# A change to a kernel

A Trainium2 kernel in raw Bass. Each change is traced through the code before it is run; then its result is given, and at the end why.

## The inputs

From the reference program:

~~~python
D_MODEL = 1024
BATCH = 1
SEQ = 256
DEPTH = 4
N_MIXERS = 3
EPS = 1e-6
N_NORMS = 6
D_FF = 2816
CONV_W = 3
ATT_HEADS = 16
ATT_HD = 64
DILATION_PAIRS = ((128, 1), (512, 4), (2048, 16))
N_GROUPS = len(DILATION_PAIRS)
ATT_BLOCK = 128
ROPE_THETA = 500000.0
ROT_DIM = ATT_HD // 4
ML_HEADS = 4
ML_DQK = 128
ML_DV = D_MODEL // ML_HEADS
ML_CHUNK = 64
ML_PROJ = 2 * ML_HEADS * ML_DQK + 2 * ML_HEADS * ML_DV + 2 * ML_HEADS
N_CONV_LAYERS = (DEPTH + 2) // 3
N_ATTN_LAYERS = (DEPTH + 1) // 3
N_MLSTM_LAYERS = DEPTH // 3
kernel_name = "hybrid_conv_dilattn_mlstm_macaron"
_drawn_inputs = setup_inputs
def setup_inputs(seed: int = 0) -> dict:
    key = jax.random.key(seed)
    ks = jax.random.split(key, 18)
    D = D_MODEL
    def w(k, shape, fan_in):
        return jax.random.normal(k, shape, jnp.float32) * fan_in ** -0.5
    return {
        "x": jax.random.normal(ks[0], (BATCH, SEQ, D), jnp.float32),
        "norm_g": 1.0 + 0.05 * jax.random.normal(ks[1], (DEPTH, N_NORMS, D), jnp.float32),
        "ffn1_wg": w(ks[2], (DEPTH, D, D_FF), D),
        "ffn1_wu": w(ks[3], (DEPTH, D, D_FF), D),
        "ffn1_wd": w(ks[4], (DEPTH, D_FF, D), D_FF),
        "ffn2_wg": w(ks[5], (DEPTH, D, D_FF), D),
        "ffn2_wu": w(ks[6], (DEPTH, D, D_FF), D),
        "ffn2_wd": w(ks[7], (DEPTH, D_FF, D), D_FF),
        "conv_w_in": w(ks[8], (N_CONV_LAYERS, D, 3 * D), D),
        "conv_k": w(ks[9], (N_CONV_LAYERS, CONV_W, D), CONV_W),
        "conv_w_out": w(ks[10], (N_CONV_LAYERS, D, D), D),
        "attn_w_in": w(ks[11], (N_ATTN_LAYERS, D, N_GROUPS * 3 * ATT_HEADS * ATT_HD), D),
        "attn_w_out": w(ks[12], (N_ATTN_LAYERS, ATT_HEADS * ATT_HD, D), ATT_HEADS * ATT_HD),
        "mlstm_w_in": w(ks[13], (N_MLSTM_LAYERS, D, ML_PROJ), D),
        "mlstm_b_i": 0.01 * jax.random.normal(ks[14], (N_MLSTM_LAYERS, ML_HEADS), jnp.float32),
        "mlstm_b_f": jnp.linspace(3.0, 6.0, ML_HEADS, dtype=jnp.float32)[None, :]
                     + 0.01 * jax.random.normal(ks[15], (N_MLSTM_LAYERS, ML_HEADS), jnp.float32),
        "mlstm_w_out": w(ks[16], (N_MLSTM_LAYERS, ML_HEADS * ML_DV, D), ML_HEADS * ML_DV),
    }
def setup_inputs(seed=0):
    import zlib
    import numpy as np
    out = dict(_drawn_inputs(seed))
    spreads = {}
    factors = {'mlstm_b_i': 56.402}
    for name, (base, spread) in spreads.items():
        noise = np.random.default_rng([zlib.crc32(name.encode()), seed]).standard_normal(out[name].shape)
        drawn = base * np.exp(spread * noise) if base else spread * noise
        out[name] = __import__('jax').numpy.asarray(drawn.astype(out[name].dtype))
    for name, factor in factors.items():
        out[name] = (out[name] * factor).astype(out[name].dtype)
    return out
~~~

## The kernel

This version passes the check below. Parts that the changes do not touch are left out, as marked.

~~~python
from contextlib import ExitStack
import concourse.bass as bass
from concourse import mybir
F32 = mybir.dt.float32
F32R = mybir.dt.float32r
ALU = mybir.AluOpType
ACT = mybir.ActivationFunctionType
P = 128
D = 1024
SEQ = 256
TILES = SEQ // P
DEPTH = 4
D_FF = 2816
EPS = 1e-6
KD = D // P
CHUNK = 256
CHUNKS = D_FF // CHUNK
FT = CHUNK // P
BLOCKS = D_FF // P
EARLY = 4
PIECE = 2048
RAW = 3
RING = 6
CONV_W = 3
CONV_STEPS = D // 256
GROUPS = ((128, 1), (512, 4), (2048, 16))
NG = len(GROUPS)
HD = 64
ROT = HD // 4
QUARTERS = 4
QH = 4
QP = 3 * NG
NH = 4
DQK = 128
# ... lines 35 to 41 stand in the diff
ATT_PIECES = QUARTERS * QP + OUT_PIECES
ML_PIECES = 12 + OUT_PIECES
LAYER_KINDS = ("conv", "att", "ml", "conv")
KINDS = [k for mixer in LAYER_KINDS for k in ("ffn", mixer, "ffn")]
COUNT = {"ffn": FFN_PIECES, "conv": CONV_PIECES, "att": ATT_PIECES, "ml": ML_PIECES}
BASE = [sum(COUNT[k] for k in KINDS[:n]) for n in range(len(KINDS) + 1)]
# ... lines 48 to 58 stand in the diff
    return {4: 4, 5: 6}.get(i, i + i // 2 - 1) if i < BLOCKS - 2 else 3 * CHUNKS - 5 + i - (BLOCKS - 2)
def down_piece(c):
    return {0: 5, CHUNKS - 3: 3 * CHUNKS - 3, CHUNKS - 2: 3 * CHUNKS - 2, CHUNKS - 1: 3 * CHUNKS - 1}.get(c, 3 * c + 4)
def build(nc, x_in, gains, stream, gate_w, gate_b, conv_k, ident_in, rope_in, att_mask_in, ml_mask_in,
          tri_in, out):
    with ExitStack() as ctx:
        def sb(name, shape, dt=F32):
            return ctx.enter_context(nc.sbuf_tensor(name, shape, dt))
        def sem(name):
            return ctx.enter_context(nc.semaphore(name))
        ps = ctx.enter_context(nc.psum_tensor("ps", [P, 8, 512], F32))
        raw = sb("raw", [P, RAW, PIECE])
# ... lines 71 to 73 left out
        xn = sb("xn", [P, TILES, D])
        gain = sb("gain", [P, 2, D])
# ... lines 76 to 81 left out
        xT_high = sb("xT_high", [P, KD, SEQ], F32R)
        xT_low = sb("xT_low", [P, KD, SEQ], F32R)
        ident = sb("ident", [P, P])
        region = sb("region", [P, REGION])
        used = [0]
        def from_region(shape, dt=F32):
            n = 1
            for s in shape:
                n *= s
            a = region[:, used[0]:used[0] + n]
            used[0] += n
            assert used[0] <= REGION, used[0]
            if dt is not F32:
                a = a.bitcast(dt)
            if len(shape) == 2:
                a = a.rearrange("p (a b) -> p a b", a=shape[0])
            if len(shape) == 3:
                a = a.rearrange("p (a b c) -> p a b c", a=shape[0], b=shape[1])
            return a
# ... lines 101 to 105 left out
        ones = sb("ones", [P, P])
        gw_raw = sb("gw_raw", [P, KD, 2 * NH])
        gw_high = sb("gw_high", [P, KD, 2 * NH], F32R)
        gw_low = sb("gw_low", [P, KD, 2 * NH], F32R)
        gate_bias = sb("gate_bias", [P, 2 * NH])
        oT_hi = sb("oT_hi", [P, KD, SEQ], F32R)
        oT_lo = sb("oT_lo", [P, KD, SEQ], F32R)
        silu = from_region([2, SEQ])
        h = from_region([2, SEQ])
        x_landed = [sem(f"x_landed{t}") for t in range(TILES)]
        ident_landed = sem("ident_landed")
        loaded = sem("loaded")
        raw_landed = [sem(f"raw_landed{n}") for n in range(RAW)]
        piece_high = sem("piece_high")
        piece_split = sem("piece_split")
        piece_used = sem("piece_used")
# ... lines 122 to 133 left out
        gain_landed = sem("gain_landed")
# ... lines 135 to 142 left out
        oT_split = sem("oT_split")
        c_copied = sem("c_copied")
        pads_zeroed = sem("pads_zeroed")
        cu_ready = sem("cu_ready")
        conv_tile0 = sem("conv_tile0")
        token_copied = sem("token_copied")
# ... lines 149 to 165 left out
        pT_done = sem("pT_done")
# ... lines 167 to 173 stand in the diff
        lf_ready = sem("lf_ready")
# ... lines 175 to 178 left out
        ml_max_ready = sem("ml_max_ready")
# ... lines 180 to 182 left out
        ml_copied = sem("ml_copied")
        ml_scores = sem("ml_scores")
        a_ready = sem("a_ready")
        den_step = sem("den_step")
        aT_in_psum = sem("aT_in_psum")
        aT_done = sem("aT_done")
        num_ready = sem("num_ready")
# ... lines 190 to 194 left out
        c_sb = from_region([2, SEQ])
        cu = from_region([2, SEQ + 2])
        z = from_region([2, SEQ])
        c_tok, cu_tok, b_tok = (from_region([TILES, 256]) for _ in range(3))
# ... lines 199 to 212 left out
# ... lines 213 to 219 stand in the diff
        exp_f = from_region([TILES, NH])
        ln_f = from_region([TILES, NH])
# ... lines 222 to 235 stand in the diff
# ... lines 236 to 242 left out
        def conv_no(sub):
            return KINDS[:sub].count("conv")
        OT = {"ffn": 0, "conv": CONV_STEPS, "att": 2 * QUARTERS, "ml": NH}
        def ot_before(sub):
            return sum(OT[k] for k in KINDS[:sub])
# ... lines 248 to 264 left out
# ... lines 265 to 273 stand in the diff
            sp.dma_start(att_mask[:, :, :], att_mask_in).then_inc(loaded, 16)
            sp.dma_start(ml_mask[:, :], ml_mask_in).then_inc(loaded, 16)
            sp.dma_start(tri[:, :], tri_in).then_inc(loaded, 16)
            sp.dma_start(gw_raw[:, :, :], gate_w).then_inc(loaded, 16)
            sp.dma_start(gate_bias[:, :], gate_b.partition_broadcast(P)).then_inc(loaded, 16)
            with sp.Fori(1, PIECES // RAW) as turn:
                for n in range(RAW):
                    sp.wait_ge(piece_split, RAW * turn + n - RAW + 1)
# ... lines 282 to 290 left out
        def _(pe):
            def products(acc, lh, ll, rh, rl, start, stop):
                nc.tensor.matmul(acc, lh, rh, start=start, stop=False)
                nc.tensor.matmul(acc, lh, rl, start=False, stop=False)
                return nc.tensor.matmul(acc, ll, rh, start=False, stop=stop)
            def weights_ready(p):
                pe.wait_ge(piece_split, p + 1)
# ... lines 298 to 310 left out
            def ffn(sub):
# ... lines 312 to 396 left out
                for t in range(TILES):
                    for c in range(CHUNKS - 3, CHUNKS):
                        if t == 0:
                            pe.wait_ge(hT_split, s0 + splits_up_to(FT * c + 1))
# ... lines 401 to 415 stand in the diff
                    if t == 0:
                        last.then_inc(y_ready, 1)
            def features_first(slot, bank):
                for j in range(2):
                    for k in range(KD):
                        cols = slice(k * 256 + j * P, k * 256 + (j + 1) * P)
                        last = products(ps[:, bank, j * SEQ:(j + 1) * SEQ], w_high[:, slot, cols],
                                        w_low[:, slot, cols], xT_high[:, k, :], xT_low[:, k, :],
                                        k == 0, k == KD - 1)
                return last
            def tokens_first(slot, acc, t):
                for k in range(KD):
                    tok, cols = slice(t * P, (t + 1) * P), slice(k * 256, (k + 1) * 256)
                    last = products(acc, xT_high[:, k, tok], xT_low[:, k, tok], w_high[:, slot, cols],
                                    w_low[:, slot, cols], k == 0, k == KD - 1)
                return last
            def conv(sub):
                w0 = w_of(sub)
                for t in range(TILES):
                    transpose_x(sub, t)
# ... lines 436 to 450 stand in the diff
                            for e, rows in enumerate((cu_tok, b_tok)):
                                for j in range(2):
                                    for t in range(TILES):
# ... lines 454 to 459 stand in the diff
# ... lines 460 to 546 left out
            def mlstm(sub):
                w0 = w_of(sub)
# ... lines 549 to 576 stand in the diff
                    if n >= 2:
                        pe.wait_ge(aT_done, n - 1)
                    for j in range(3):
                        last = nc.tensor.transpose(ps[:, 4 + n % 2, j * P:(j + 1) * P], a[:, n % 2, j * P:(j + 1) * P],
                                                   ident[:, :])
# ... lines 582 to 641 stand in the diff
                act.wait_ge(raw_landed[p % RAW], 16 * (p // RAW + 1) + 32 * turn)
                if p >= RING:
                    act.wait_ge(piece_used, p - RING + 1 + RING * turn)
                nc.scalar.activation(w_high[:, p % RING, :], raw[:, p % RAW, :], ACT.Copy).then_inc(piece_high, 1)
# ... lines 646 to 653 left out
            def square_x(joint, t):
                if joint:
                    act.wait_ge(x_updated, TILES * (joint - 1) + t + 1)
                else:
# ... lines 658 to 665 stand in the diff
                                         ACT.Copy).then_inc(xT_high_done, 1)
            def silu_of(sub, i, turn=0):
                if i < EARLY and early(i)[1] == 0:
                    act.wait_ge(gu_ready, 2 * ffn_no(sub) + early(i)[0] + 1)
                else:
                    p = early_piece(early(i)[0]) + 1 if i < EARLY else block_piece(i)
                    act.wait_ge(piece_used, w_of(sub) + p + 1 + RING * turn)
# ... lines 673 to 682 left out
            def joint_part(joint):
# ... lines 684 to 688 left out
                if joint == SUBLAYERS:
                    square_y(joint, 1)
# ... lines 691 to 699 stand in the diff
                    high(w0 + 3)
# ... lines 701 to 752 left out
            def conv(sub):
                w0, n0 = w_of(sub), CONV_STEPS * conv_no(sub)
                def copy_token_rows(t, part, to):
                    if t == 0:
# ... lines 757 to 763 stand in the diff
                copy_token_rows(0, 0, c_tok)
# ... lines 765 to 770 left out
                for s in range(1, CONV_STEPS):
                    p = w0 + 3 * s
# ... lines 773 to 779 stand in the diff
                    if s == 1:
                        o_high(0)
                    high(p + 7)
                    o_high(s)
            def attention(sub):
                w0 = w_of(sub)
                with act.Fori(0, QUARTERS // 2) as turn:
                    for qs in range(2):
                        quarter = 2 * turn + qs
                        head0, part0 = QH * quarter, NG * QH * quarter
                        def copy_out(i, t):
                            if t == 0:
                                act.wait_ge(proj_ready, QP * quarter + i + 1)
                            else:
                                act.wait_ge(piece_used, w0 + QP * qs + i + 1 + 3 * RING * turn)
                            if i >= QK:
                                to, bank = v[:, i - QK, t, :], ((0, 1), (7, 0), (1, 0))[i - QK][t]
                            else:
                                to, bank = qk[:, i % 2, t, :], 2 + (2 * i + t) % 3
                            nc.scalar.activation(to, ps[:, bank, 0:256], ACT.Copy).then_inc(proj_copied, 1)
# ... lines 800 to 818 left out
                        def o_high(j):
                            act.wait_ge(o_ready, 2 * quarter + j + 1)
                            nc.scalar.activation(oT_hi[:, bass.ds(2 * quarter + j, 1), :].rearrange("p a b -> p (a b)"),
                                                 ps[:, O_BANK[j], 0:SEQ], ACT.Copy).then_inc(oT_high_done, 1)
# ... lines 823 to 843 left out
                        o_high(1)
            def mlstm(sub):
# ... lines 846 to 867 stand in the diff
                    act.wait_ge(ml_max_ready, 1)
                    if n == 0:
                        act.wait_ge(ml_floor_sum, 1)
                        nc.scalar.activation(floor_e, floor_in, ACT.Exp).then_inc(ml_floor, 1)
                    nc.scalar.activation(decay[:, n % 2, 0:P], masked_row(n, 0), ACT.Exp, bias=neg_m[:, n, 0:1])
                    nc.scalar.activation(decay[:, n % 2, P:3 * P], masked_row(n, 1), ACT.Exp,
# ... lines 874 to 903 stand in the diff
                if kind != "ffn":
                    high(w_of(sub) + 4)
# ... lines 906 to 910 left out
        def _(dve):
            nc.vector.memset(minus_half[:, :], -0.5).then_inc(consts_set, 1)
            nc.vector.memset(ones[:, :], 1.0).then_inc(consts_set, 1)
            def low(p, turn=0):
                if p >= PIECES:
                    return
                dve.wait_ge(piece_high, p + 1 + RING * turn)
                nc.vector.tensor_tensor(w_low[:, p % RING, :], raw[:, p % RAW, :], w_high[:, p % RING, :],
                                        ALU.subtract).then_inc(piece_split, 1)
            def update_x(joint, t):
# ... lines 921 to 927 left out
                scale = 0.5 if KINDS[joint - 1] == "ffn" else 1.0
                nc.vector.scalar_tensor_tensor(out=x[:, t, :], in0=xn[:, t, :], scalar=scale, in1=x[:, t, :],
                                               op0=ALU.mult, op1=ALU.add).then_inc(x_updated, 1)
            def pre_norm(joint, t):
                dve.wait_ge(x_rstd, TILES * joint + t + 1)
                if joint == 0:
# ... lines 934 to 941 stand in the diff
                                            ps[:, xT_bank(joint, t, b), :].rearrange("p (k c) -> p k c", k=4),
                                            xT_high[:, 4 * b:4 * b + 4, cols], ALU.subtract).then_inc(xT_split, 1)
# ... lines 944 to 958 left out
            def joint_part(joint):
                w0 = w_of(joint)
                if joint:
                    update_x(joint, 0)
                    if not after_ffn(joint):
                        low(w0 + 2)
# ... lines 965 to 972 stand in the diff
# ... lines 973 to 1023 left out
            def conv(sub):
                w0, layer = w_of(sub), conv_no(sub)
                n0, o0 = CONV_STEPS * layer, ot_before(sub)
# ... lines 1027 to 1029 left out
                for t in range(TILES):
                    dve.wait_ge(token_copied, 4 * layer + 2 * t + 1)
                    if t == 0:
# ... lines 1033 to 1044 stand in the diff
                        nc.vector.tensor_copy(cu[:, :, 2:SEQ + 2], ps[:, T_BANK, :].rearrange("p (j c) -> p j c", j=2))\
                            .then_inc(cu_ready, 1)
                    else:
                        low(p + 5)
                        dve.wait_ge(c_copied, (CONV_STEPS - 1) * layer + s)
                        dve.wait_ge(piece_used, p + 2)
# ... lines 1051 to 1122 left out
                        def o_low(j):
                            dve.wait_ge(oT_high_done, o0 + 2 * quarter + j + 1)
                            at = bass.ds(2 * quarter + j, 1)
                            nc.vector.tensor_tensor(oT_lo[:, at, :].rearrange("p a b -> p (a b)"),
                                                    ps[:, O_BANK[j], 0:SEQ],
                                                    oT_hi[:, at, :].rearrange("p a b -> p (a b)"),
                                                    ALU.subtract).then_inc(oT_split, 1)
# ... lines 1130 to 1141 left out
            def mlstm(sub):
                w0, o0 = w_of(sub), ot_before(sub)
# ... lines 1144 to 1150 stand in the diff
                step.then_inc(gate_step, 1)
# ... lines 1152 to 1155 left out
                nc.vector.tensor_tensor(neg_abs, forget, neg_f, ALU.min).then_inc(gate_step, 1)
# ... lines 1157 to 1164 stand in the diff
                nc.vector.tensor_tensor(r_col, gates[:, :, 0:NH], cum, ALU.subtract).then_inc(gate_step, 1)
                dve.wait_ge(gate_step, 5)
                for n in range(NH):
                    if n >= 2:
                        dve.wait_ge(rows_in_psum, n - 1)
                    for t in range(TILES):
# ... lines 1171 to 1181 stand in the diff
                                                          ALU.add, ALU.max, rmax[:, n, 1:2])
                last.then_inc(ml_masked, 1)
                dve.wait_ge(ml_masked, 1)
                nc.vector.tensor_scalar(neg_m, rmax, 0.0, -1.0, ALU.max, ALU.mult).then_inc(ml_max_ready, 1)
                dve.wait_ge(ml_max_ready, 1)
                nc.vector.tensor_tensor(floor_in, neg_m, cum.rearrange("p t n -> p n t"), ALU.subtract)\
                    .then_inc(ml_floor_sum, 1)
                def a_of(n):
                    dve.wait_ge(ml_scores, n + 1)
                    dve.wait_ge(decay_ready, n + 1)
# ... lines 1192 to 1198 stand in the diff
                    dve.wait_ge(a_ready, n + 1)
# ... lines 1200 to 1206 left out
                    dve.wait_ge(den_step, 4 * n + 3)
# ... lines 1208 to 1214 stand in the diff
                    for t in range(TILES):
                        nc.vector.scalar_tensor_tensor(out=mh[:, n % 2, t, :], in0=ps[:, 6 + n % 2, t * DV:(t + 1) * DV],
                                                       scalar=mrden[:, n, t:t + 1], in1=mog[:, n, t, :], op0=ALU.mult,
                                                       op1=ALU.mult).then_inc(mh_scaled, 1)
# ... lines 1219 to 1235 stand in the diff
# ... lines 1236 to 1261 left out
def lay_out(inputs):
    import numpy as np
    w = {k: np.asarray(v) for k, v in inputs.items()}
    stream = np.empty((PIECES, P, PIECE), np.float32)
    def columns(m, c, n):
# ... lines 1267 to 1273 stand in the diff
# ... lines 1274 to 1291 left out
        elif kind == "att":
            for quarter in range(QUARTERS):
                for i, third in enumerate([3 * g + e for g in range(NG) for e in range(2)] + [3 * g + 2 for g in range(NG)]):
# ... lines 1295 to 1302 stand in the diff
    conv_k = np.ascontiguousarray(w["conv_k"].reshape(2, CONV_W, KD, P).transpose(3, 0, 1, 2))
# ... lines 1304 to 1330 left out
~~~

## The check

Each version is built for the chip and then run in the instruction-level simulator with its race detector on. The run must end, and the outputs must be finite and agree with the reference within bounds. A version can fail by a data race, a semaphore race, a deadlock, NaN or inf, wrong values, a read of memory that it has not written, or a refusal by the build. The simulator fills memory that was never written with NaN and refuses most reads of bytes that still belong to an earlier tile.

## Change 1, to the kernel above

~~~diff
--- before.py
+++ after.py
@@ -35,7 +35,7 @@
 DV = D // NH
 NEG = -1e30
 MASK_LOW = -3e38
-REGION = 8900
+REGION = 9900
 FFN_PIECES = 3 * CHUNKS
 OUT_PIECES = 4
 CONV_PIECES = 3 * CONV_STEPS + OUT_PIECES
@@ -48,11 +48,12 @@
 PIECES = BASE[-1]
 SUBLAYERS = len(KINDS)
 QK = 2 * NG
+ML_ORDER = (8, 9, 10, 0, 1, 2, 3, 4, 5, 6, 7, 11)
 GU_BANK = 0
 T_BANK = 2
 Y_BANK = 4
 O_BANK = (1, 0)
-CONV_BANKS = ((4, 5, 0), (1, 6, 7))
+FIRST_BANKS = ((4, 5, 0), (1, 6, 7))
 def early_piece(c):
     return 2 * c
 def block_piece(i):
@@ -167,7 +168,10 @@
         o_ready = sem("o_ready")
         gw_high_done = sem("gw_high_done")
         gw_split = sem("gw_split")
+        ml_tile0 = sem("ml_tile0")
         gates_in_psum = sem("gates_in_psum")
+        gT_copied = sem("gT_copied")
+        gates_turned = sem("gates_turned")
         gate_step = sem("gate_step")
         gate_exp = sem("gate_exp")
         gate_ln = sem("gate_ln")
@@ -213,7 +217,8 @@
         mqT = from_region([NH, SEQ])
         mkT = from_region([NH, SEQ])
         mv = from_region([NH, TILES, DV])
-        mog = region[:, 0:2 * NH * SEQ].rearrange("p (a b c) -> p a b c", a=NH, b=TILES)
+        mog = from_region([NH, TILES, DV])
+        gT = from_region([SEQ])
         gates = from_region([TILES, 2 * NH])
         neg_f = from_region([TILES, NH])
         neg_abs = from_region([TILES, NH])
@@ -222,14 +227,14 @@
         lf = from_region([TILES, NH])
         cum = from_region([TILES, NH])
         r_col = from_region([TILES, NH])
-        diag = from_region([2, TILES * P])
+        diag = xn[:, :, 3 * TILES * P:4 * TILES * P]
         decay = from_region([2, 3 * P])
         rmax = from_region([NH, TILES])
         neg_m = from_region([NH, TILES])
         floor_in = from_region([NH, TILES])
         floor_e = from_region([NH, TILES])
         a = from_region([2, 3 * P])
-        aT = from_region([NH, 3 * P])
+        aT = from_region([2, 3 * P])
         mden = from_region([NH, TILES])
         neg_den = from_region([NH, TILES])
         abs_den = from_region([NH, TILES])
@@ -265,9 +270,10 @@
         block = ctx.enter_context(nc.Block())
         @block.sync
         def _(sp):
-            for t in range(TILES):
-                sp.dma_start(x[:, t, :], x_in[t * P:(t + 1) * P, :]).then_inc(x_landed[t], 16)
-            for n in range(RAW):
+            sp.dma_start(x[:, 0, :], x_in[0:P, :]).then_inc(x_landed[0], 16)
+            sp.dma_start(raw[:, 0, :], stream[0]).then_inc(raw_landed[0], 16)
+            sp.dma_start(x[:, 1, :], x_in[P:2 * P, :]).then_inc(x_landed[1], 16)
+            for n in range(1, RAW):
                 sp.dma_start(raw[:, n, :], stream[n]).then_inc(raw_landed[n], 16)
             sp.dma_start(conv_kT[:, :, :, :], conv_k).then_inc(loaded, 16)
             sp.dma_start(rope[:, :, :, :], rope_in).then_inc(loaded, 16)
@@ -401,15 +407,16 @@
                         down(c, w0 + down_piece(c), t)
             def project_out(sub):
                 p0 = w_of(sub + 1) - OUT_PIECES
-                pe.wait_ge(oT_split, ot_before(sub + 1))
                 for t in range(TILES):
                     tok = slice(t * P, (t + 1) * P)
                     for q in range(OUT_PIECES):
                         slot = (p0 + q) % RING
                         weights_ready(p0 + q)
+                        if t == 0 and q % 2 == 0:
+                            pe.wait_ge(oT_split, ot_before(sub) + OT[KINDS[sub]] * (q // 2 + 1) // 2)
                         for k4 in range(4):
-                            k, cols = 4 * (q % 2) + k4, slice(k4 * 512, (k4 + 1) * 512)
-                            last = products(ps[:, Y_BANK + 2 * t + q // 2, :], oT_hi[:, k, tok], oT_lo[:, k, tok],
+                            k, cols = 4 * (q // 2) + k4, slice(k4 * 512, (k4 + 1) * 512)
+                            last = products(ps[:, Y_BANK + 2 * t + q % 2, :], oT_hi[:, k, tok], oT_lo[:, k, tok],
                                             w_high[:, slot, cols], w_low[:, slot, cols], k == 0, k == KD - 1)
                         if t == 1:
                             last.then_inc(piece_used, 1)
@@ -436,15 +443,15 @@
                     x_ready(sub, t)
                     for part in range(3):
                         weights_ready(w0 + part)
-                        last = tokens_first((w0 + part) % RING, ps[:, CONV_BANKS[t][part], 0:256], t)
+                        last = tokens_first((w0 + part) % RING, ps[:, FIRST_BANKS[t][part], 0:256], t)
                         last.then_inc(conv_tile0 if t == 0 else piece_used, 1)
                 for s in range(1, CONV_STEPS):
                     for part in range(3):
                         p = w0 + 3 * s + part
                         if p == w0 + 3:
-                            pe.wait_ge(token_copied, 4 * conv_no(sub) + 1)
+                            pe.wait_ge(token_copied, 4 * conv_no(sub) + 3)
                         weights_ready(p)
-                        features_first(p % RING, CONV_BANKS[(s + 1) % 2][part]).then_inc(piece_used, 1)
+                        features_first(p % RING, FIRST_BANKS[s % 2][part]).then_inc(piece_used, 1)
                         if p == w0 + 3:
                             pe.wait_ge(token_copied, 4 * conv_no(sub) + 4)
                             pe.wait_ge(token_cu_ready, 2 * conv_no(sub) + 2)
@@ -454,6 +461,7 @@
                                         last = nc.tensor.transpose(ps[:, T_BANK + e, j * SEQ + t * P:j * SEQ + (t + 1) * P],
                                                                    rows[:, t, j * P:(j + 1) * P], ident[:, :])
                             last.then_inc(step0_in_psum, 1)
+                pe.wait_ge(cu_ready, CONV_STEPS * (conv_no(sub) + 1) - 1)
                 project_out(sub)
             def attention(sub):
                 w0 = w_of(sub)
@@ -549,28 +557,34 @@
                 for t in range(TILES):
                     transpose_x(sub, t)
                     x_ready(sub, t)
+                    for i in range(3):
+                        weights_ready(w0 + i)
+                        last = tokens_first((w0 + i) % RING, ps[:, FIRST_BANKS[t][i], 0:256], t)
+                        last.then_inc(ml_tile0 if t == 0 else piece_used, 1)
                 pe.wait_ge(gw_split, 1)
                 pe.wait_ge(loaded, CONSTS)
-                for t in range(TILES):
-                    tok = slice(t * P, (t + 1) * P)
-                    for k in range(KD):
-                        last = products(ps[:, 6, t * 2 * NH:(t + 1) * 2 * NH], xT_high[:, k, tok], xT_low[:, k, tok],
-                                        gw_high[:, k, :], gw_low[:, k, :], k == 0, k == KD - 1)
+                for k in range(KD):
+                    last = products(ps[0:2 * NH, 2, 0:SEQ], gw_high[:, k, :], gw_low[:, k, :], xT_high[:, k, :],
+                                    xT_low[:, k, :], k == 0, k == KD - 1)
                 last.then_inc(gates_in_psum, 1)
-                def feature_piece(i):
+                def feature_piece(i, bank):
                     weights_ready(w0 + i)
-                    features_first((w0 + i) % RING, i % 4).then_inc(piece_used, 1)
+                    pe.wait_ge(ml_copied, i - 2)
+                    features_first((w0 + i) % RING, bank).then_inc(piece_used, 1)
                 def token_piece(i):
                     weights_ready(w0 + i)
-                    pe.wait_ge(ml_copied, i - 4 + 1)
+                    pe.wait_ge(ml_copied, i + 2)
                     for t in range(TILES):
-                        last = tokens_first((w0 + i) % RING, ps[:, i % 4, t * 256:(t + 1) * 256], t)
+                        last = tokens_first((w0 + i) % RING, ps[:, (i + 1) % 2, t * 256:(t + 1) * 256], t)
                     last.then_inc(piece_used, 1)
                 def scores(n):
+                    if n == 0:
+                        pe.wait_ge(ml_copied, 10)
+                        pe.wait_ge(ml_max_ready, 1)
                     if n >= 2:
                         pe.wait_ge(a_ready, n - 1)
-                    nc.tensor.matmul(ps[:, 6 + n % 2, 0:P], mqT[:, n, 0:P], mkT[:, n, 0:P], start=True, stop=True)
-                    nc.tensor.matmul(ps[:, 6 + n % 2, P:3 * P], mqT[:, n, P:2 * P], mkT[:, n, :], start=True,
+                    nc.tensor.matmul(ps[:, 2 + n % 2, 0:P], mqT[:, n, 0:P], mkT[:, n, 0:P], start=True, stop=True)
+                    nc.tensor.matmul(ps[:, 2 + n % 2, P:3 * P], mqT[:, n, P:2 * P], mkT[:, n, :], start=True,
                                      stop=True).then_inc(ml_scores, 1)
                 def transpose_a(n):
                     pe.wait_ge(a_ready, n + 1)
@@ -582,60 +596,74 @@
                     last.then_inc(aT_in_psum, 1)
                 def numerator(n):
                     pe.wait_ge(aT_done, n + 1)
+                    pe.wait_ge(ml_copied, 11 + n)
                     if n >= 2:
                         pe.wait_ge(mh_scaled, 2 * (n - 1))
-                    nc.tensor.matmul(ps[:, 6 + n % 2, 0:DV], aT[:, n, 0:P], mv[:, n, 0, :], start=True, stop=True)
+                    nc.tensor.matmul(ps[:, 6 + n % 2, 0:DV], aT[:, n % 2, 0:P], mv[:, n, 0, :], start=True, stop=True)
                     for s in range(2):
-                        last = nc.tensor.matmul(ps[:, 6 + n % 2, DV:2 * DV], aT[:, n, (s + 1) * P:(s + 2) * P],
+                        last = nc.tensor.matmul(ps[:, 6 + n % 2, DV:2 * DV], aT[:, n % 2, (s + 1) * P:(s + 2) * P],
                                                 mv[:, n, s, :], start=s == 0, stop=s == 1)
                     last.then_inc(num_ready, 1)
                 def transpose_out(n):
                     pe.wait_ge(mh_scaled, 2 * n + 2)
-                    pe.wait_ge(aT_done, NH)
-                    if n >= 2:
+                    if n < 2:
+                        pe.wait_ge(a_ready, n + 3)
+                    else:
                         pe.wait_ge(oT_split, ot_before(sub) + n - 1)
                     for j in range(2):
                         for t in range(TILES):
-                            last = nc.tensor.transpose(ps[:, 4 + n % 2, j * SEQ + t * P:j * SEQ + (t + 1) * P],
+                            last = nc.tensor.transpose(ps[:, 2 + n % 2, j * SEQ + t * P:j * SEQ + (t + 1) * P],
                                                        mh[:, n % 2, t, j * P:(j + 1) * P], ident[:, :])
                     last.then_inc(mhT_in_psum, 1)
-                feature_piece(0)
-                feature_piece(1)
+                feature_piece(3, 4)
+                pe.wait_ge(ml_copied, 5)
+                pe.wait_ge(gT_copied, 1)
+                for t in range(TILES):
+                    last = nc.tensor.transpose(ps[:, 6, t * 2 * NH:(t + 1) * 2 * NH], gT[0:2 * NH, t * P:(t + 1) * P],
+                                               ident[0:2 * NH, 0:2 * NH])
+                last.then_inc(gates_turned, 1)
+                feature_piece(4, 5)
+                pe.wait_ge(ml_copied, 6)
                 pe.wait_ge(lf_ready, 1)
                 nc.tensor.matmul(ps[:, 7, 0:NH], tri[:, :], lf[:, 0, :], start=True, stop=True)
                 nc.tensor.matmul(ps[:, 7, NH:2 * NH], ones[:, :], lf[:, 0, :], start=True, stop=False)
                 nc.tensor.matmul(ps[:, 7, NH:2 * NH], tri[:, :], lf[:, 1, :], start=False,
                                  stop=True).then_inc(cum_in_psum, 1)
-                feature_piece(2)
-                feature_piece(3)
+                feature_piece(5, 0)
                 for n in range(NH):
                     pe.wait_ge(diag_ready, n + 1)
-                    nc.tensor.matmul(ps[:, 4 + n // 2, n % 2 * SEQ:n % 2 * SEQ + SEQ], ones[:, :], diag[:, n % 2, :],
+                    nc.tensor.matmul(ps[:, 2 + n // 2, n % 2 * SEQ:n % 2 * SEQ + SEQ], ones[:, :], diag[:, n % 2, :],
                                      start=True, stop=True).then_inc(rows_in_psum, 1)
-                for n in range(NH):
-                    token_piece(4 + n)
-                    if n == 0:
-                        pe.wait_ge(ml_copied, 4)
-                        pe.wait_ge(ml_max_ready, 1)
-                    scores(n)
-                    if n:
-                        transpose_a(n - 1)
-                for n in range(NH):
-                    token_piece(8 + n)
-                    if n == 0:
-                        transpose_a(NH - 1)
-                    numerator(n)
-                    if n:
-                        transpose_out(n - 1)
-                transpose_out(NH - 1)
+                feature_piece(6, 1)
+                token_piece(7)
+                scores(0)
+                token_piece(8)
+                scores(1)
+                transpose_a(0)
+                token_piece(9)
+                scores(2)
+                transpose_a(1)
+                numerator(0)
+                token_piece(10)
+                scores(3)
+                transpose_a(2)
+                numerator(1)
+                transpose_out(0)
+                token_piece(11)
+                transpose_a(3)
+                numerator(2)
+                transpose_out(1)
+                numerator(3)
+                transpose_out(2)
+                transpose_out(3)
                 project_out(sub)
             program = {"ffn": ffn, "conv": conv, "att": attention, "ml": mlstm}
             for sub, kind in enumerate(KINDS):
                 program[kind](sub)
         @block.scalar
         def _(act):
+            act.dma_start(gain[:, 1, :], gains[0].partition_broadcast(P)).then_inc(gain_landed, 16)
             act.dma_start(ident[:, :], ident_in).then_inc(ident_landed, 16)
-            act.dma_start(gain[:, 1, :], gains[0].partition_broadcast(P)).then_inc(gain_landed, 16)
             def high(p, turn=0):
                 if p >= PIECES:
                     return
@@ -658,8 +686,8 @@
                     act.wait_ge(x_landed[t], 16)
                 nc.scalar.activation(xn[:, t, :], x[:, t, :], ACT.Square, scale=1.0 / 32,
                                      accum_out=mean_x[:, t:t + 1]).then_inc(x_mean, 1)
-            def xT(joint, t):
-                for b in range(2):
+            def xT(joint, t, halves=(0, 1)):
+                for b in halves:
                     act.wait_ge(xT_in_psum, 4 * joint + 2 * t + b + 1)
                     nc.scalar.activation(xT_high[:, 4 * b:4 * b + 4, t * P:(t + 1) * P],
                                          ps[:, xT_bank(joint, t, b), :].rearrange("p (k c) -> p k c", k=4),
@@ -691,9 +719,10 @@
                     return
                 square_x(joint, 0)
                 if joint == 0:
+                    xT(joint, 0, (0,))
+                    high(0)
+                    xT(joint, 0, (1,))
                     square_x(joint, 1)
-                    high(0)
-                    xT(joint, 0)
                     for p in range(1, 4):
                         high(p)
                 else:
@@ -757,7 +786,7 @@
                         act.wait_ge(conv_tile0, 3 * conv_no(sub) + part + 1)
                     else:
                         act.wait_ge(piece_used, w0 + part + 1)
-                    nc.scalar.activation(to[:, t, :], ps[:, CONV_BANKS[t][part], 0:256], ACT.Copy).then_inc(token_copied, 1)
+                    nc.scalar.activation(to[:, t, :], ps[:, FIRST_BANKS[t][part], 0:256], ACT.Copy).then_inc(token_copied, 1)
                 def o_high(s):
                     act.wait_ge(conv_ready, n0 + s + 1)
                     nc.scalar.activation(oT_hi[:, 2 * s:2 * s + 2, :], z, ACT.Copy).then_inc(oT_high_done, 1)
@@ -773,7 +802,7 @@
                     act.wait_ge(piece_used, p + 1)
                     if s >= 2:
                         act.wait_ge(cu_ready, n0 + s)
-                    nc.scalar.activation(c_sb.rearrange("p a b -> p (a b)"), ps[:, CONV_BANKS[(s + 1) % 2][0], :],
+                    nc.scalar.activation(c_sb.rearrange("p a b -> p (a b)"), ps[:, FIRST_BANKS[s % 2][0], :],
                                          ACT.Copy).then_inc(c_copied, 1)
                     high(p + 5)
                     high(p + 6)
@@ -846,22 +875,34 @@
                 w0 = w_of(sub)
                 act.wait_ge(loaded, CONSTS)
                 nc.scalar.activation(gw_high[:, :, :], gw_raw[:, :, :], ACT.Copy).then_inc(gw_high_done, 1)
+                def gate_out(i, t):
+                    if i == 3:
+                        act.wait_ge(piece_used, w0 + 12)
+                        to, at = mog[:, 3, :, :].rearrange("p a b -> p (a b)"), ps[:, 0, :]
+                    else:
+                        act.wait_ge(*((piece_used, w0 + i + 1) if t else (ml_tile0, i + 1)))
+                        to, at = mog[:, i, t, :], ps[:, FIRST_BANKS[t][i], 0:256]
+                    nc.scalar.activation(to, at, ACT.Sigmoid).then_inc(ml_copied, 1)
+                for t in range(TILES):
+                    for i in range(3):
+                        gate_out(i, t)
+                        if t or i == 2:
+                            high(w0 + 5 + (i + 1 if t else 0))
+                act.wait_ge(gates_in_psum, 1)
+                nc.scalar.activation(gT[0:2 * NH, :], ps[0:2 * NH, 2, 0:SEQ], ACT.Copy).then_inc(gT_copied, 1)
                 act.wait_ge(gate_step, 3)
                 nc.scalar.activation(exp_f, neg_abs, ACT.Exp).then_inc(gate_exp, 1)
                 act.wait_ge(gate_exp, 1)
                 nc.scalar.activation(ln_f, exp_f, ACT.Ln, bias=1.0).then_inc(gate_ln, 1)
                 def copy_out(i):
                     act.wait_ge(piece_used, w0 + i + 1)
-                    if i < 4:
-                        to = (mqT if i < 2 else mkT)[:, 2 * (i % 2):2 * (i % 2) + 2, :].rearrange("p a b -> p (a b)")
-                        nc.scalar.activation(to, ps[:, i % 4, :], ACT.Copy, scale=1.0 if i < 2 else DQK ** -0.5)\
-                          .then_inc(ml_copied, 1)
-                    elif i < 8:
-                        nc.scalar.activation(mv[:, i - 4, :, :].rearrange("p a b -> p (a b)"), ps[:, i % 4, :],
-                                             ACT.Copy).then_inc(ml_copied, 1)
+                    if i < 7:
+                        n, bank = (i - 3) % 2, (4, 5, 0, 1)[i - 3]
+                        to = (mqT if i < 5 else mkT)[:, 2 * n:2 * n + 2, :]
                     else:
-                        nc.scalar.activation(mog[:, i - 8, :, :].rearrange("p a b -> p (a b)"), ps[:, i % 4, :],
-                                             ACT.Sigmoid).then_inc(ml_copied, 1)
+                        to, bank = mv[:, i - 7, :, :], (i + 1) % 2
+                    nc.scalar.activation(to.rearrange("p a b -> p (a b)"), ps[:, bank, :], ACT.Copy,
+                                         scale=DQK ** -0.5 if 5 <= i < 7 else 1.0).then_inc(ml_copied, 1)
                 def decay_of(n):
                     if n >= 2:
                         act.wait_ge(a_ready, n - 1)
@@ -874,30 +915,30 @@
                                          bias=neg_m[:, n, 1:2]).then_inc(decay_ready, 1)
                 def copy_aT(n):
                     act.wait_ge(aT_in_psum, n + 1)
-                    nc.scalar.activation(aT[:, n, :], ps[:, 4 + n % 2, 0:3 * P], ACT.Copy).then_inc(aT_done, 1)
+                    if n >= 2:
+                        act.wait_ge(num_ready, n - 1)
+                    nc.scalar.activation(aT[:, n % 2, :], ps[:, 4 + n % 2, 0:3 * P], ACT.Copy).then_inc(aT_done, 1)
                 def o_high(n):
                     act.wait_ge(mhT_in_psum, n + 1)
-                    nc.scalar.activation(oT_hi[:, 2 * n:2 * n + 2, :].rearrange("p a b -> p (a b)"), ps[:, 4 + n % 2, :],
+                    nc.scalar.activation(oT_hi[:, 2 * n:2 * n + 2, :].rearrange("p a b -> p (a b)"), ps[:, 2 + n % 2, :],
                                          ACT.Copy).then_inc(oT_high_done, 1)
-                for i in range(4):
+                for i in range(3, 7):
                     copy_out(i)
-                    high(w0 + i + 5)
-                decay_of(0)
+                    high(w0 + i + 6)
+                    if i >= 5:
+                        decay_of(i - 5)
                 for n in range(NH):
-                    if n + 1 < NH:
-                        decay_of(n + 1)
-                    copy_out(4 + n)
-                    high(w0 + 4 + n + 5)
+                    copy_out(7 + n)
                     if n:
                         copy_aT(n - 1)
-                for n in range(NH):
-                    copy_out(8 + n)
-                    if n == 0:
-                        copy_aT(NH - 1)
-                    high(w0 + 8 + n + 5)
-                    if n:
-                        o_high(n - 1)
-                o_high(NH - 1)
+                    if 1 <= n < 3:
+                        decay_of(n + 1)
+                    high(w0 + 13 + n)
+                o_high(0)
+                gate_out(3, None)
+                copy_aT(3)
+                for n in range(1, NH):
+                    o_high(n)
             program = {"ffn": ffn, "conv": conv, "att": attention, "ml": mlstm}
             for sub, kind in enumerate(KINDS):
                 joint_part(sub)
@@ -934,8 +975,8 @@
                     dve.wait_ge(gain_landed, 16)
                 nc.vector.scalar_tensor_tensor(out=xn[:, t, :], in0=x[:, t, :], scalar=rstd_x[:, t:t + 1],
                                                in1=gain[:, 1, :], op0=ALU.mult, op1=ALU.mult).then_inc(xn_ready, 1)
-            def xT(joint, t):
-                for b in range(2):
+            def xT(joint, t, halves=(0, 1)):
+                for b in halves:
                     dve.wait_ge(xT_high_done, 4 * joint + 2 * t + b + 1)
                     cols = slice(t * P, (t + 1) * P)
                     nc.vector.tensor_tensor(xT_low[:, 4 * b:4 * b + 4, cols],
@@ -965,8 +1006,11 @@
                 if joint < SUBLAYERS:
                     pre_norm(joint, 0)
                     if joint == 0:
+                        xT(joint, 0, (0,))
                         low(0)
-                    xT(joint, 0)
+                        xT(joint, 0, (1,))
+                    else:
+                        xT(joint, 0)
                 if joint:
                     update_x(joint, 1)
                 if joint == SUBLAYERS:
@@ -1033,12 +1077,12 @@
                         dve.wait_ge(conv_tile0, 3 * layer + 2)
                     else:
                         dve.wait_ge(piece_used, w0 + 2)
-                    nc.vector.tensor_tensor(cu_tok[:, t, :], c_tok[:, t, :], ps[:, CONV_BANKS[t][1], 0:256],
+                    nc.vector.tensor_tensor(cu_tok[:, t, :], c_tok[:, t, :], ps[:, FIRST_BANKS[t][1], 0:256],
                                             ALU.mult).then_inc(token_cu_ready, 1)
                     low(w0 + 5 + t)
                 low(w0 + 7)
                 for s in range(CONV_STEPS):
-                    p, n, banks = w0 + 3 * s, n0 + s, CONV_BANKS[(s + 1) % 2]
+                    p, n, banks = w0 + 3 * s, n0 + s, FIRST_BANKS[s % 2]
                     b = ps[:, banks[2] if s else T_BANK + 1, :].rearrange("p (j c) -> p j c", j=2)
                     if s == 0:
                         dve.wait_ge(step0_in_psum, layer + 1)
@@ -1144,7 +1188,9 @@
                 dve.wait_ge(loaded, CONSTS)
                 dve.wait_ge(gw_high_done, 1)
                 nc.vector.tensor_tensor(gw_low[:, :, :], gw_raw[:, :, :], gw_high[:, :, :], ALU.subtract).then_inc(gw_split, 1)
-                dve.wait_ge(gates_in_psum, 1)
+                for i in range(5, 9):
+                    low(w0 + i)
+                dve.wait_ge(gates_turned, 1)
                 for t in range(TILES):
                     step = nc.vector.tensor_tensor(gates[:, t, :], ps[:, 6, t * 2 * NH:(t + 1) * 2 * NH],
                                                    gate_bias[:, :], ALU.add)
@@ -1157,8 +1203,7 @@
                 dve.wait_ge(gate_ln, 1)
                 nc.vector.scalar_tensor_tensor(out=lf, in0=forget, scalar=0.0, in1=ln_f, op0=ALU.min,
                                                op1=ALU.subtract).then_inc(lf_ready, 1)
-                low(w0 + 5)
-                low(w0 + 6)
+                low(w0 + 9)
                 dve.wait_ge(cum_in_psum, 1)
                 nc.vector.tensor_copy(cum, ps[:, 7, 0:2 * NH].rearrange("p (t n) -> p t n", t=TILES)).then_inc(gate_step, 1)
                 dve.wait_ge(gate_step, 4)
@@ -1171,11 +1216,10 @@
                         last = nc.vector.tensor_scalar(diag[:, n % 2, t * P:(t + 1) * P], ident[:, :],
                                                        r_col[:, t, n:n + 1], None, ALU.mult)
                     last.then_inc(diag_ready, 1)
-                low(w0 + 7)
-                low(w0 + 8)
+                low(w0 + 10)
                 for n in range(NH):
                     dve.wait_ge(rows_in_psum, n + 1 if n % 2 else n + 2)
-                    rows = ps[:, 4 + n // 2, n % 2 * SEQ:n % 2 * SEQ + SEQ]
+                    rows = ps[:, 2 + n // 2, n % 2 * SEQ:n % 2 * SEQ + SEQ]
                     nc.vector.tensor_tensor_reduce(masked_row(n, 0), rows[:, 0:P], ml_mask[:, P:2 * P], 1.0, MASK_LOW,
                                                    ALU.add, ALU.max, rmax[:, n, 0:1])
                     last = nc.vector.tensor_tensor_reduce(masked_row(n, 1), rows, ml_mask[:, :], 1.0, MASK_LOW,
@@ -1192,7 +1236,7 @@
                     if n >= 2:
                         dve.wait_ge(aT_in_psum, n - 1)
                     for t, cols in ((0, slice(0, P)), (1, slice(P, 3 * P))):
-                        last = nc.vector.tensor_tensor_reduce(a[:, n % 2, cols], ps[:, 6 + n % 2, cols],
+                        last = nc.vector.tensor_tensor_reduce(a[:, n % 2, cols], ps[:, 2 + n % 2, cols],
                                                               decay[:, n % 2, cols], 1.0, 0.0, ALU.mult, ALU.add,
                                                               mden[:, n, t:t + 1])
                     last.then_inc(a_ready, 1)
@@ -1208,7 +1252,7 @@
                     nc.vector.reciprocal(mrden[:, n, :], safe_den[:, n, :]).then_inc(den_step, 1)
                 def gated_h(n):
                     dve.wait_ge(num_ready, n + 1)
-                    dve.wait_ge(ml_copied, 8 + n + 1)
+                    dve.wait_ge(ml_copied, 6 if n < 3 else 15)
                     dve.wait_ge(den_step, 4 * n + 4)
                     if n >= 2:
                         dve.wait_ge(mhT_in_psum, n - 1)
@@ -1219,17 +1263,21 @@
                 def o_low(n):
                     dve.wait_ge(oT_high_done, o0 + n + 1)
                     nc.vector.tensor_tensor(oT_lo[:, 2 * n:2 * n + 2, :].rearrange("p a b -> p (a b)"),
-                                            ps[:, 4 + n % 2, :], oT_hi[:, 2 * n:2 * n + 2, :].rearrange("p a b -> p (a b)"),
+                                            ps[:, 2 + n % 2, :], oT_hi[:, 2 * n:2 * n + 2, :].rearrange("p a b -> p (a b)"),
                                             ALU.subtract).then_inc(oT_split, 1)
+                low(w0 + 11)
                 for n in range(NH):
                     a_of(n)
-                    low(w0 + 9 + n)
-                for n in range(NH):
-                    gated_h(n)
-                    low(w0 + 13 + n)
-                    if n:
-                        o_low(n - 1)
-                o_low(NH - 1)
+                    if n >= 2:
+                        gated_h(n - 2)
+                    low(w0 + 12 + n)
+                low(w0 + 16)
+                o_low(0)
+                gated_h(2)
+                o_low(1)
+                gated_h(3)
+                o_low(2)
+                o_low(3)
             program = {"ffn": ffn, "conv": conv, "att": attention, "ml": mlstm}
             for sub, kind in enumerate(KINDS):
                 joint_part(sub)
@@ -1267,7 +1315,7 @@
         return m[:, c:c + n].reshape(KD, P, n).transpose(1, 0, 2)
     def put_out(p, m):
         for q in range(OUT_PIECES):
-            stream[p + q] = columns(m, 512 * (q // 2), 512)[:, 4 * (q % 2):4 * (q % 2) + 4].reshape(P, PIECE)
+            stream[p + q] = columns(m, 512 * (q % 2), 512)[:, 4 * (q // 2):4 * (q // 2) + 4].reshape(P, PIECE)
     done = {"ffn": 0, "conv": 0, "att": 0, "ml": 0}
     for sub, kind in enumerate(KINDS):
         p, n = BASE[sub], done[kind]
@@ -1295,8 +1343,8 @@
                     stream[p + QP * quarter + i] = columns(w["attn_w_in"][n], third * D + 256 * quarter, 256).reshape(P, PIECE)
             put_out(p + QP * QUARTERS, w["attn_w_out"][n])
         else:
-            for i in range(12):
-                stream[p + i] = columns(w["mlstm_w_in"][n], 256 * i, 256).reshape(P, PIECE)
+            for i, step in enumerate(ML_ORDER):
+                stream[p + i] = columns(w["mlstm_w_in"][n], 256 * step, 256).reshape(P, PIECE)
             put_out(p + 12, w["mlstm_w_out"][n])
     gate_w = np.ascontiguousarray(columns(w["mlstm_w_in"][0], 12 * 256, 2 * NH))
     gate_b = np.concatenate([w["mlstm_b_i"][0], w["mlstm_b_f"][0]])
~~~

### Trace

1. Hunks in order.
- REGION goes from 8900 to 9900.
- ML_ORDER is new, and CONV_BANKS becomes FIRST_BANKS.
- Three semaphores are new: ml_tile0, gT_copied, gates_turned.
- mog gets its own space and gT is new. diag moves into xn, and aT shrinks to two buffers.
- The first DMAs are reordered.
- project_out gets a split oT wait and a new k/bank order, with put_out to match.
- Conv steps use FIRST_BANKS[s % 2], with token_copied +3 and a cu_ready wait.
- mlstm is rewritten on PE, ACT and DVE.
- The joint 0 start interleaves xT halves with piece 0.
- lay_out uses ML_ORDER.

2. Does the region hold? The words are mqT 1024, mkT 1024, mv 2048, mog 2048, gT 256, making 6400. Gates and the four small gate tiles add 48, lf/cum/r_col 24, decay 768, the four row tiles 32, a 768, aT 768. That is 8808. Five denominator tiles (40) and mh (1024) reach 9872, under 9900. The same sum for the old code is 8848 under 8900, so the tally is plausible. Total SBUF grows by 4000 bytes; hidden allocations prevent a full sum.

3. Could diag in xn be overwritten or stale? It is `xn[:, :, 768:1024]`. The transposes that read xn end before xT_high_done, which DVE waits for. masked_row is not printed. If it strides 256 per head, only head 3 meets diag, and head 3 waits for rows_in_psum 4, after every diag matmul. If it packs two 384-wide heads per tile row, columns 768 onward are free. Both natural layouts hold, though the line is unseen.

4. Startup. ACT now runs `xT(joint, 0, (0,))`, `high(0)`, `xT(joint, 0, (1,))`, then square_x(0,1). Could tile 0 need tile 1's mean? For later joints update_x(joint,1) follows xT(joint,0) on DVE, so the x_rstd of tile 0 cannot depend on tile 1. DVE does half 0, low(0), half 1, in the order ACT produces them: xT_high_done 1, piece_high 1, xT_high_done 2. There is no cycle. The gain and ident DMAs have separate semaphores.

5. Conv banks. Tile 0 uses (4,5,0), tile 1 (1,6,7). Step 1 now takes (1,6,7). Its first product writes bank 1, so c of tile 1 must be copied. DVE's own wait `4 * layer + 2 * t + 1` puts that at count 3, which is the new PE wait. Parts 1 and 2 write banks 6 and 7 after token_copied 4 and token_cu_ready 2. Step 2 uses 4,5,0, whose tile 0 readers are covered by those same counts. Step 3 reuses bank 1: piece w0+9 is made high by `high(p + 6)` of s=1, after the copy of c. ACT and DVE use the same s % 2.

6. project_out after conv. Tile 0 writes banks 4 and 5, last read by step 2. The wait is cu_ready ≥ n0+3, so the cu products of steps 0 to 2 are done; that cu also needed c_copied, covering bank 4. Tile 1 writes 6 and 7 (step 3) after the full oT_split at t=0, q=2. Is k order right? q=0,1 give k 0–3 into two banks, q=2,3 give k 4–7; start falls at k=0 and stop at 7. put_out stores columns by q%2 and rows by q//2, matching. Half counts are 2 of 4 for conv and ml, 4 of 8 for attention, covering k 0–3.

7. Attention's project_out may start banks 4 and 5 before the last o_low. o_high and o_low read banks 1 and 0. Bank 4 holds qk, consumed before the last score products. Other readers lie in left-out lines; PE's final o product must already have waited for their results.

8. mlstm first tiles. Pieces 0–2 are steps 8,9,10, the output gates of heads 0–2. ACT's ml_copied becomes 1,2,3 for banks 4,5,0 and 4,5,6 for banks 1,6,7. Each read waits on ml_tile0 or piece_used. high(w0+8) needs piece_used w0+3, which PE gives at tile 1. Its raw load needs the split of w0+5, which DVE does after gw_split. No cycle.

9. Gates. The product has lhsT of 8 columns and 256 moving, so out is `ps[0:2 * NH, 2, 0:SEQ]`; bank 2's transposes were split before x_ready. ACT copies to gT[0:8]; PE waits for gT_copied and ml_copied 5 (bank 6 read), then transposes with an 8×8 identity into [128,8]. gT rows 8 onward are never read. DVE waits on gates_turned. Bank 7 for cum waits for ml_copied 6.

10. Feature pieces. Piece 3 to bank 4 waits 1; 4 to bank 5 waits 2; 5 to bank 0 waits 3; 6 to bank 1 waits 4. Each names the reader of that bank. copy_out 3..6 give counts 7..10; q is pieces 3 and 4, k is 5 and 6, and the scale falls on 5 and 6. DVE's low(9) waits for ACT's high(9), which follows copy_out(3); PE had finished piece 3 already. low(10) needs piece 4, ahead of PE's lf_ready wait. Rows go to banks 2 and 3; bank 2 was freed by gT_copied.

11. Token pieces. 7 to bank 0 waits 9, 8 to bank 1 waits 10, 9 waits 11, 10 waits 12, 11 waits 13: each the previous reader of that bank. copy_out 7..10 give 11..14 and gate_out(3) gives 15. numerator(n) waits 11+n, exactly mv[n].

12. Slots in mlstm's tail. scores(0) waits for ml_max_ready, after DVE's row reads; scores(2), (3) wait for a_ready 1, 2. copy_aT(2) overwrites aT[0] after num_ready 1; copy_aT(3) after num_ready 2. transpose_out(0) writes bank 2 after a_ready 3, transpose_out(1) bank 3 after a_ready 4; n=2,3 wait for oT_split +1, +2. gated_h(2) reuses mh[0] after mhT_in_psum 1. gated_h waits 6 for heads 0–2, 15 for head 3.

13. Deadlock walk.
- PE: scores(2), transpose_a(1), numerator(0). ACT gives copy_aT(0) after copy_out(8), then decay(2).
- DVE: a_of(2), gated_h(0), low(14), a_of(3), gated_h(1). decay(3) comes before high(15), and low(14) needs only high(14).
- PE transpose_a(3) needs a_of(3), already reachable; token 11 precedes it, so ACT's gate_out(3) and then copy_aT(3) proceed, releasing numerator(3).
- o_high(0) needs transpose_out(0), issued before token 11. high(16) needs piece_used w0+11, given by token 10.
- DVE o_low(0), gated_h(2), o_low(1), gated_h(3) match transpose_out(1), (2), (3).

The walk ends.

14. mlstm's project_out writes banks 4 and 5 after numerators 2 and 3 waited for aT_done 3 and 4, and banks 6 and 7 after mh_scaled 8. The Trainium skill's PSUM page makes two engines on one bank and quadrant an error; no such pair appears here.

15. Forecast: no fault was found. The riskiest new access is project_out into banks 4 and 5 before all oT is split; conv closes it with `pe.wait_ge(cu_ready, CONV_STEPS * (conv_no(sub) + 1) - 1)`. Residual risk lies in unseen attention and masked_row lines and the space total. A pass is expected.

Verdict before the run: it passes the check (chance of passing: 84 in 100).

### Result

The version passed the check.

## Why change 1 passed

A near version failed with a data race:

~~~text
PsumBankConflict: PSUM bank conflict (core 0): PE WRITE(ps) and the earlier Activation READ(ps) both use PSUM bank 4, partitions 0-31, and nothing orders them: the earlier instruction is Activation instruction #119 and engine PE is only synchronized with Activation instructions through #116.
Prior Instruction I-11149 : ACT Activation wait:S[cu_ready]>=3 out=[dt.float32@region_set:[[9900, 128], [1, 512]]] in=[dt.float32@ps_set+2048:[[4096, 128], [1, 512]], 0, 1, 0] func=ActivationFunctionType.Copy  update:S[c_copied]++1
[cut]
~~~

From that version to this one:

~~~diff
--- before.py
+++ after.py
@@ -450,7 +450,7 @@
                         p = w0 + 3 * s + part
                         if p == w0 + 3:
-                            pe.wait_ge(token_copied, 4 * conv_no(sub) + 1)
+                            pe.wait_ge(token_copied, 4 * conv_no(sub) + 3)
                         weights_ready(p)
-                        features_first(p % RING, FIRST_BANKS[(s + 1) % 2][part]).then_inc(piece_used, 1)
+                        features_first(p % RING, FIRST_BANKS[s % 2][part]).then_inc(piece_used, 1)
                         if p == w0 + 3:
                             pe.wait_ge(token_copied, 4 * conv_no(sub) + 4)
@@ -462,4 +462,5 @@
                                                                    rows[:, t, j * P:(j + 1) * P], ident[:, :])
                             last.then_inc(step0_in_psum, 1)
+                pe.wait_ge(cu_ready, CONV_STEPS * (conv_no(sub) + 1) - 1)
                 project_out(sub)
             def attention(sub):
@@ -802,5 +803,5 @@
                     if s >= 2:
                         act.wait_ge(cu_ready, n0 + s)
-                    nc.scalar.activation(c_sb.rearrange("p a b -> p (a b)"), ps[:, FIRST_BANKS[(s + 1) % 2][0], :],
+                    nc.scalar.activation(c_sb.rearrange("p a b -> p (a b)"), ps[:, FIRST_BANKS[s % 2][0], :],
                                          ACT.Copy).then_inc(c_copied, 1)
                     high(p + 5)
@@ -1082,5 +1083,5 @@
                 low(w0 + 7)
                 for s in range(CONV_STEPS):
-                    p, n, banks = w0 + 3 * s, n0 + s, FIRST_BANKS[(s + 1) % 2]
+                    p, n, banks = w0 + 3 * s, n0 + s, FIRST_BANKS[s % 2]
                     b = ps[:, banks[2] if s else T_BANK + 1, :].rearrange("p (j c) -> p j c", j=2)
                     if s == 0:
~~~

The easiest place to break is `project_out` after a convolution. Its first half now waits only for `oT_split` of half the steps, yet tile 0 writes banks 4 and 5 at once (`Y_BANK = 4`). Here step 3 uses `FIRST_BANKS[s % 2]`, that is banks 1, 6 and 7, so banks 4 and 5 were last used by step 2. The added `pe.wait_ge(cu_ready, CONV_STEPS * (conv_no(sub) + 1) - 1)` demands count 3 in the first convolution. The third `cu` reads bank 5, and it first waited for the second `c_copied`, which ended the read of bank 4. Banks 6 and 7 are written only by tile 1, after the full `oT_split`.

The near version used `FIRST_BANKS[(s + 1) % 2]` and had no such wait. Its step 3 therefore read bank 4. The message names that read: input at `ps_set+2048` (2048 / 512 = bank 4), `wait:S[cu_ready]>=3`, which is `n0 + s` at s = 3, updating `c_copied`. PE's write is likely the first `project_out` product. The added wait alone would not cover that read, since the read itself starts only after `cu_ready` 3. The rule, that two engines on one PSUM bank and quadrant must be ordered, is in the message and in the Trainium skill's PSUM page.

The trace in hindsight. The forecast was right. Step 6 decided it: it took `cu_ready` count 3 back to `c_copied` for bank 4, and put step 3 in banks 6 and 7 behind the full `oT_split`. The recount agrees on 8808 and 9872 words, the `ml_copied` counts 1 to 15, and the piece waits. Step 3 on `masked_row`, step 4 on the start of later joints and step 7 on attention's banks rested partly on left-out lines. The pass settles these for the simulator run only; the chip was not run.

To carry over. When a wait for all results is split so that output matmuls start earlier, list which PSUM banks the early part overwrites, and check that the last reader of each bank is ordered before it, since the shortened wait may have been what ordered it.
